# A change to a kernel

A Trainium2 kernel in raw Bass. Each change is traced through the code before it is run; then its result is given, and at the end why.

## The inputs

From the reference program:

~~~python
D_MODEL = 1024
BATCH = 1
SEQ = 256
DEPTH = 1
DEC_BATCH = 1
DEC_SEQ = 64
PAST_LEN = 512
CHUNK = 64
EPS = 1e-6
D_S5 = 512
S5_GROUP = 16
S5_GROUPS = D_S5 // S5_GROUP
S5_STATE = 64
ML_HEADS = 4
ML_HEAD_DIM = 128
D_ML = ML_HEADS * ML_HEAD_DIM
N_EXPERTS = 32
TOP_K = 4
D_FF = 1024
SWIGLU_LIMIT = 7.0
SWIGLU_ALPHA = 1.702
MOE_BLOCK = 128
D_IN = D_S5 + 4 * D_ML + 2 * ML_HEADS + 2 * D_MODEL
kernel_name = 'hybrid_s5_mlstm_moe_stream_step'
~~~

The reference program's inputs, by name, type and shape:

~~~text
x_prompt: float32 [1, 256, 1024]
x_sample: float32 [1, 64, 1024]
state_s5_re: float32 [1, 1, 32, 64]
state_s5_im: float32 [1, 1, 32, 64]
state_ml_C: float32 [1, 1, 4, 128, 128]
state_ml_n: float32 [1, 1, 4, 128]
state_ml_m: float32 [1, 1, 4]
norm_mix: float32 [1, 1024]
w_in: float32 [1, 1024, 4616]
b_ig: float32 [1, 4]
b_fg: float32 [1, 4]
s5_a_re: float32 [1, 32, 64]
s5_a_im: float32 [1, 32, 64]
s5_log_dt: float32 [1, 32]
s5_b_re: float32 [1, 32, 64, 16]
s5_b_im: float32 [1, 32, 64, 16]
s5_c_re: float32 [1, 32, 16, 64]
s5_c_im: float32 [1, 32, 16, 64]
s5_d: float32 [1, 512]
w_s5_glu: float32 [1, 512, 2048]
ml_gn: float32 [1, 512]
w_ml_out: float32 [1, 512, 1024]
w_out: float32 [1, 1024, 1024]
norm_moe: float32 [1, 1024]
w_router: float32 [1, 1024, 32]
b_router: float32 [1, 32]
w_gate_up: float32 [1, 32, 1024, 2048]
b_gate_up: float32 [1, 32, 2048]
w_down: float32 [1, 32, 1024, 1024]
b_down: float32 [1, 32, 1024]
norm_final: float32 [1024]
~~~

## The kernel

This version passes the check below. Parts that the changes do not touch are left out, as marked.

~~~python
from contextlib import ExitStack
import numpy as np
import concourse.bass as bass
from concourse import mybir
P = 128
ALU = mybir.AluOpType
ACT = mybir.ActivationFunctionType
AX_X = mybir.AxisListType.X
F32 = mybir.dt.float32
BF16 = mybir.dt.bfloat16
I32 = mybir.dt.int32
U32 = mybir.dt.uint32
D = 1024
DK = D // P
TP, TS = 256, 64
T = TP + TS
TILES = [(0, 128), (128, 128), (256, 64)]
# ... lines 18 to 22 left out
H, HD = 4, 128
NE, TOPK, FF = 32, 4, 1024
FK = FF // P
SLOT = 64
MAXB = -(-T // SLOT)
# ... lines 28 to 41 left out
CHUNK = 2048
# ... lines 43 to 64 left out
def hybrid_stream_step(nc, a, out):
    with ExitStack() as ctx:
# ... lines 67 to 69 left out
        def S(name):
            if name not in sems:
                sems[name] = ctx.enter_context(nc.semaphore(name))
            return sems[name]
# ... lines 74 to 76 left out
            def start(self, ins):
                self.count += 1
                ins.then_inc(self.sem, 1)
# ... lines 80 to 84 left out
        FIRST = CHUNKS * CHUNK
        big = sb("big", [P, FIRST + 3 * DK * T + 4 * T])
        ring, after = big[:, 0:FIRST], big[:, FIRST:]
        m2 = sb("m2", [P, 12288])
        acc = sb("acc", [P, 3, D])
        uT = sb("uT", [P, 4, T])
        bgu3 = sb("bgu3", [P, 2 * FF], BF16)
# ... lines 92 to 94 left out
        tab = sb("tab", [P, NE, 6])
# ... lines 96 to 99 left out
        psum = ctx.enter_context(nc.psum_tensor("psum", [P, 8, 512], F32))
        PJ = [psum[:, 0], psum[:, 1], psum[:, 4], psum[:, 5]]
        GB, UB, DB, HB, XB, PTB, CB = 0, 1, 2, 3, 4, 5, 6
        XT = (2, 6, 4)
        ident = cst[:, C_ID:C_ID + P]
        ones = cst[:, C_ONE:C_ONE + P]
        def flat(t):
            n = len(t.shape)
            if n == 2:
                return t[:, :]
            names = " ".join("abcde"[:n - 1])
            return t.rearrange(f"p {names} -> p ({names})")
        def cut(ap, *dims):
            names = "abcde"[:len(dims)]
            return ap.rearrange(f"p ({' '.join(names)}) -> p {' '.join(names)}", **dict(zip(names, dims)))
        gates = cut(after[:, 0:2 * DK * T], 2, DK, T)
        xnT = cut(after[:, 2 * DK * T:3 * DK * T], DK, T)
        oT = cut(after[:, 3 * DK * T:], 4, T)
        class Space:
            def __init__(self, buf, start=0, end=None):
                self.buf, self.at, self.end = buf, start, end or buf.shape[1]
            def take(self, *dims):
                n = int(np.prod(dims))
                self.at += n
                assert self.at <= self.end
                return cut(self.buf[:, self.at - n:self.at], *dims) if len(dims) > 1 else self.buf[:, self.at - n:self.at]
        r = Space(ring)
# ... lines 127 to 131 left out
        WORK = r.at
# ... lines 133 to 136 left out
        WORK_END = r.at
        qT, kT, vT = r.take(4, T), r.take(4, T), r.take(4, T)
        wg = r.take(DK, 36)
        cst2 = r.take(C_ALL - C_KEEP)
        w = Space(ring, WORK, WORK_END)
        bnat, bpad = w.take(2, NJ, S5C), w.take(2, NJ, 32)
        cnat, cpad = w.take(2, 4, S5P), w.take(2, 4, 2, S5P)
        w = Space(ring, WORK, WORK_END)
        num = w.take(H, HD + 1)[0:CH]
        hn = w.take(H, HD)[0:CH]
        vw = w.take(H, HD + 1)[0:CH]
        w = Space(ring)
# ... lines 149 to 155 stand in the diff
        vecs = w.take(P)[0:16]
        c0n = w.take(H, P)
        n0n = w.take(P)[0:H]
        gS, gM = gates[:, 0], gates[:, 1]
        wr = cut(m2[:, 0:3 * CHUNK], 3, CHUNK)
        w = Space(m2, 3 * CHUNK)
        xn = w.take(3, D)
        w = Space(m2, 3 * CHUNK)
        ttmp = [w.take(NJ // 2, P), w.take(NJ // 2, P)]
        btmp2 = w.take(4, NJ, S5C)
        w = Space(m2, 3 * CHUNK)
        kn = w.take(NC, H, HD)[0:CH]
        WT_AT = w.at
        wt = w.take(H, NC, CH)[0:CH]
        cn = w.take(2, H, HD + 1)
        cn0 = w.take(H, HD + 1)
        gtmp = [m2[:, m2.shape[1] - T:], m2[:, WT_AT:WT_AT + T]]
# ... lines 173 to 178 stand in the diff
        pw = w.take(3, P)
        pt = w.take(T)
        cur = w.take(6)
        csel = w.take(SLOT // 2).bitcast(BF16)[0:3 * NE]
# ... lines 183 to 194 stand in the diff
        brt = flat(oT[:, :, :])[:, D:D + NE]
        wrt = cut(flat(uT[:, :, :])[:, D:4 * T], DK, NE)
        w = Space(sm)
# ... lines 198 to 205 left out
        top = [(w.take(NE), w.take(8), w.take(8).bitcast(U32), w.take(16)) for _ in TILES]
        msk = w.take(3, NE)
        tk = w.take(NE)
        (R_IG, R_LF, R_B, R_M, R_A, R_AL, R_WI, R_WE) = range(8)
        rows = [oT[0:H, k, :] for k in range(4)]
        rows += [flat(cn)[0:H, k * T:(k + 1) * T] for k in range(3)]
        rows.insert(R_M, rm[:, :])
        def by_chunk(k):
            return cut(rows[k], NC, CH)
# ... lines 215 to 221 left out
        for g in range(18):
            c = 256 * g if g < 10 else GATE0 + 2 * H + 256 * (g - 10)
            groups.append([(DK, 0, w_in[:, :, c:c + 256])])
        for g in range(4):
            groups.append([(4, 0, w_glu[:, :, 256 * g:256 * g + 256]),
                           (4, 256, w_glu[:, :, D + 256 * g:D + 256 * g + 256])])
        for g in range(2):
            groups.append([(4, 0, w_ml[:, :, 512 * g:512 * g + 512])])
        for g in range(4):
            groups.append([(DK, 0, w_out[:, :, 256 * g:256 * g + 256])])
        landed, total = [], [0, 0, 0]
        for g, dmas in enumerate(groups):
# ... lines 234 to 257 left out
        for c in range(NC):
            plan[ML_AT + 2 * c].append(("chunk", c))
            plan[ML_AT + 2 * c].append(("group_root", c))
            plan[ML_AT + 2 * c + (2 if c < NCP else 3)].append(("turn", c))
# ... lines 262 to 272 left out
        def expert_chunk(eng, turn_, r, c):
            e, k = turn_ * TURN + r, slot(r, c)
            dst = big[:, k * CHUNK:(k + 1) * CHUNK]
            if c < GU_CHUNKS:
# ... lines 277 to 284 stand in the diff
            for i, (t0, n) in enumerate(TILES):
                sp.dma_start(acc[0:n, i, :], x_rows[i]).then_inc(S(f"x_landed{i}"), 16)
# ... lines 287 to 290 left out
            for g, dmas in enumerate(groups):
                if g >= 3:
                    sp.wait_ge(S("group_used"), g - 2)
                for kk, c0, src in dmas:
                    dst = cut(wr[:, g % 3], kk, CHUNK // kk)[:, :, c0:c0 + src.shape[2]]
                    sp.dma_start(dst, src).then_inc(S(f"slot_landed{g % 3}"), 16)
                if g == 0:
                    for n, x in ((A_RE, a["s5_a_re"][0]), (A_IM, a["s5_a_im"][0]), (H0R, a["state_s5_re"][0, 0]), (H0I, a["state_s5_im"][0, 0])):
                        sp.dma_start(prm[:, n, :], by_tile(x)).then_inc(S("prm_landed"), 16)
# ... lines 300 to 307 stand in the diff
                    sp.wait_ge(S("co_read"), 4)
                    for i, (t0, n) in enumerate(TILES):
                        sp.dma_start(acc[0:n, i, :], x_rows[i]).then_inc(S("res_landed"), 16)
                    sp.dma_start(nmb, a["norm_moe"][0:1, :].to_broadcast([P, D])).then_inc(S("res_landed"), 16)
# ... lines 312 to 319 stand in the diff
                if g >= 24:
# ... lines 321 to 331 stand in the diff
                expert_chunk(sp, 0, 1, c)
            sp.wait_ge(S("cum_ready"), 1)
            def load_expert(turn_, r, peeled=False):
                e = turn_ * TURN + r
                if r != 1 or not peeled:
                    before = sp.value_load(cum[0:1, bass.ds(e - 1, 1)], min_val=0, max_val=NE * MAXB)
                    for c in range(RING - CHUNKS):
                        sp.wait_ge(S("chunks_used"), before * CHUNKS + (c + 2 * CHUNKS - RING + 1))
                        expert_chunk(sp, turn_, r, c)
                before = sp.value_load(cum[0:1, bass.ds(e, 1)], min_val=1, max_val=NE * MAXB)
                for c in range(RING - CHUNKS, CHUNKS):
                    sp.wait_ge(S("chunks_used"), before * CHUNKS + (c + CHUNKS - RING + 1))
# ... lines 344 to 349 left out
            for i, (t0, n) in enumerate(TILES):
# ... lines 351 to 354 left out
        def _(pe):
            def turn(dst, src, n):
                return pe.transpose(dst, src, ident[0:n, 0:n])
# ... lines 358 to 362 left out
            def project(j, g, kk, rhs, col):
# ... lines 364 to 366 left out
                w = cut(wr[:, g % 3], kk, CHUNK // kk)
# ... lines 368 to 370 left out
            def group_used(j):
                pe.wait_ge(S("pj_done"), j + 1)
                pe.sem_inc(S("group_used"), 1)
# ... lines 374 to 383 left out
            def state_in(_):
# ... lines 385 to 387 left out
                turn(psum[:, 7, 0:H], n0n, H).then_inc(S("setup_turned"), 1)
# ... lines 389 to 496 left out
            def states_out(s):
# ... lines 498 to 502 left out
                turn(psum[0:H, 7, 0:P], cn[:, s, :, HD], P).then_inc(S("co_done"), 1)
# ... lines 504 to 515 left out
            turn(psum[:, 0, 0:16], vecs, 16).then_inc(S("vcT"), 1)
# ... lines 517 to 544 left out
            for i in range(8):
                j = T_ML + i
                project(j, G_ML + i // 4, 4, oT, (i % 4) * P)
# ... lines 548 to 551 left out
            for g in range(G_OUT, G_OUT + 4):
                pe.wait_ge(S(f"slot_landed{g % 3}"), landed[g])
                for i, (t0, n) in enumerate(TILES):
                    pe.wait_ge(S(f"pj_free{j % 2}"), last_read(j))
                    for k in range(DK):
                        mm = pe.matmul(bank(j)[0:n, 0:256], gS[:, k, t0:t0 + n], cut(wr[:, g % 3], DK, 256)[:, k, :],
                                       start=(k == 0), stop=(k == DK - 1))
# ... lines 559 to 561 left out
            def rows_turned(i):
                t0, n = TILES[i]
                pe.wait_ge(S("xm_ready"), i + 1)
                for k in range(DK):
                    mm = turn(psum[:, XT[i] + k // 4, (k % 4) * P:(k % 4) * P + n], xm[i][0:n, k * P:(k + 1) * P], n)
                mm.then_inc(S("xmT"), 1)
            def logits(i):
# ... lines 569 to 576 stand in the diff
            pe.wait_ge(S("wrt_landed"), 32)
            logits(0)
            rows_turned(2)
            logits(1)
            logits(2)
            for i, (t0, n) in enumerate(TILES):
                pe.wait_ge(S("mask_ready"), i + 1)
# ... lines 584 to 590 stand in the diff
            mm.then_inc(S("ranks"), 1)
# ... lines 592 to 601 stand in the diff
                if i == 0:
                    pe.wait_ge(S("osb_ready"), g + 1)
                    pe.wait_ge(S("pt_ready"), g + 1)
                pe.wait_ge(S("added"), 6 * g + (2 * i + 2))
                pe.sem_inc(S("combine_go"), 1)
                for hf in range(2):
                    s64 = slice(SLOT * hf, SLOT * hf + SLOT)
# ... lines 609 to 615 stand in the diff
                e = turn_ * TURN + r
                first = pe.value_load(cum[0:1, bass.ds(e, 1)], min_val=0, max_val=NE * MAXB)
                end = pe.value_load(cum[0:1, bass.ds(e + 1, 1)], min_val=1, max_val=NE * MAXB)
                with pe.Fori(first, end) as g:
                    pe.wait_ge(S("gu_read"), 2 * g + 2)
                    pe.wait_ge(S("xe_ready"), g + 1)
                    for c in range(GU_CHUNKS):
                        pe.wait_ge(S(f"w_landed{slot(r, c)}"), 16 * loads(turn_, r, c))
                        for gu in range(2):
                            for hf in range(2):
                                base = slot(r, c) * CHUNK + gu * FF + hf * 512
                                mm = pe.matmul(psum[SLOT * hf:SLOT * hf + SLOT, GB + gu, :], xeT[:, c, :], big[:, base:base + 512],
                                               start=(c == 0), stop=(c == GU_CHUNKS - 1), skip_group_check=True)
# ... lines 629 to 631 left out
                        if c == 6:
                            pe.wait_ge(S("csel_ready"), g + 1)
                            for gu in range(2):
                                for hf in range(2):
                                    base = gu * FF + hf * 512
                                    pe.matmul(psum[SLOT * hf:SLOT * hf + SLOT, GB + gu, :], csel, bgu3[0:3 * NE, base:base + 512],
                                              start=False, stop=False, skip_group_check=True)
                    pe.wait_ge(S("pw_ready"), g + 1)
                    for i, (t0, n) in enumerate(TILES):
                        mm = turn(psum[:, PTB, t0:t0 + n], pw[0:n, i, :], n)
                    mm.then_inc(S("pt_done"), 1)
                    gather(g + 1)
# ... lines 644 to 650 stand in the diff
                        mm = pe.matmul(psum[SLOT * hf:SLOT * hf + SLOT, DB, :], csel, bd3[:, hf * 512:(hf + 1) * 512],
                                       start=True, stop=False, skip_group_check=True)
                    mm.then_inc(S("csel_used"), 1)
                    for c in range(DN_CHUNKS):
# ... lines 655 to 660 left out
                        for k in range(2):
                            m, half = (2 * c + k) % 4, (2 * c + k) // 4
                            for hf in range(2):
                                base = k_down * CHUNK + k * D + hf * 512
                                mm = pe.matmul(psum[SLOT * hf:SLOT * hf + SLOT, DB, :], hT[:, m, half, :], big[:, base:base + 512],
                                               start=False, stop=(c == DN_CHUNKS - 1 and k == 1), skip_group_check=True)
# ... lines 667 to 674 left out
        def _(act):
            do = Order(act, "act_order")
            for i, (t0, n) in enumerate(TILES):
# ... lines 678 to 685 left out
            for k, x in enumerate((a["s5_c_re"][0], a["s5_c_im"][0])):
                act.dma_start(cnat[:, k], x.rearrange("g c s -> (g c) s").rearrange("(q r) s -> r q s", r=P)).then_inc(S("cnat_landed"), 16)
            for k, x in enumerate((a["s5_b_re"][0], a["s5_b_im"][0])):
# ... lines 689 to 701 left out
            def evac(j, dst, func=ACT.Copy, scale=1.0):
                act.wait_ge(S("pj_done"), j + 1)
                nc.scalar.activation(dst, bank(j)[:, 0:T], func, scale=scale).then_inc(S(f"pj_free{j % 2}"), 1)
            def publish(j, name):
                act.wait_ge(S("pj_free0"), j // 2 + 1)
                act.wait_ge(S("pj_free1"), (j + 1) // 2)
                act.sem_inc(S(name), 1)
            def gate_rows(_):
# ... lines 710 to 713 left out
                act.sem_inc(S("gate_rows"), 1)
                act.wait_ge(S("fabs"), 1)
                do(nc.scalar.activation(rows[R_A], rows[R_B], ACT.Exp, scale=-1.0))
                nc.scalar.activation(rows[R_AL], rows[R_A], ACT.Ln, bias=1.0).then_inc(S("softplus"), 1)
            def state_in(_):
                act.wait_ge(S("setup_turned"), SETUP_STATE)
                do(nc.scalar.copy(cn0[:, :, 0:HD], cut(psum[:, 6, :], H, HD)))
                nc.scalar.copy(cn0[:, :, HD], psum[:, 7, 0:H]).then_inc(S("setup_read"), 1)
            def c_matrix(_):
                act.wait_ge(S("setup_turned"), SETUP_C)
                do(nc.scalar.copy(flat(ctt[:, 0]), psum[:, 6, :]))
                nc.scalar.mul(flat(ctt[:, 1]), psum[:, 7, :], -1.0).then_inc(S("setup_read"), 1)
            def b_matrix(_):
# ... lines 727 to 730 left out
                act.sem_inc(S("setup_read"), 1)
# ... lines 732 to 735 left out
            def row_columns(_):
# ... lines 737 to 739 left out
                nc.scalar.copy(flat(dec), psum[:, 3, 0:H * NC]).then_inc(S("cols_ready"), 1)
# ... lines 741 to 743 left out
            def natural(c):
                for i in (2 * c, 2 * c + 1):
# ... lines 746 to 748 left out
                    dst = kn[:, c] if i % 2 == 0 else vn[:, c, :, 0:HD]
                    nc.scalar.copy(dst, cut(psum[0:CH, 6 + i % 2, :], H, HD)).then_inc(S("nat_read"), 1)
# ... lines 751 to 753 left out
            def states_out(s):
                act.wait_ge(S("co_done"), s + 1)
                nc.scalar.copy(flat(stage[s][0]), psum[:, 6, :]).then_inc(S("co_read"), 1)
                nc.scalar.copy(stage[s][1], psum[0:H, 7, 0:P]).then_inc(S("co_read"), 1)
# ... lines 758 to 771 left out
            for j in range(T_GLU):
# ... lines 773 to 783 left out
                elif j < 20:
                    if j == 16:
                        act.wait_ge(S("dm_done"), H)
                    evac(j, oT[:, j - 16, :], ACT.Sigmoid)
# ... lines 788 to 805 left out
            for i in range(16):
# ... lines 807 to 811 left out
                        act.wait_ge(S("glu_done"), i // 2 - 1)
                    evac(j, gtmp[i // 2 % 2], ACT.Sigmoid)
# ... lines 814 to 827 stand in the diff
            def root(i):
                n = TILES[i][1]
                act.wait_ge(S("x1_ready"), i + 1)
                nc.scalar.activation(rest[0:n, i, :], acc[0:n, i, :], ACT.Square, accum_out=st[0:n, i:i + 1]).then_inc(S("ss"), 1)
# ... lines 832 to 834 left out
            for i, (t0, n) in enumerate(TILES):
# ... lines 836 to 839 left out
                nc.scalar.copy(parts[0:n, 0, i, :], xm[i][0:n, :]).then_inc(S("hi_ready"), 1)
                if i > 0:
                    middle(i - 1, P)
# ... lines 843 to 849 stand in the diff
            with act.Fori(0, NE) as e:
                first = act.value_load(cum[0:1, bass.ds(e, 1)], min_val=0, max_val=NE * MAXB)
                end = act.value_load(cum[0:1, bass.ds(e + 1, 1)], min_val=1, max_val=NE * MAXB)
                with act.Fori(first, end) as g:
                    act.wait_ge(S("gu_read"), 2 * g + 3)
                    nc.scalar.activation(sg, gm, ACT.Sigmoid, scale=ALPHA).then_inc(S("sg_ready"), 1)
                    act.wait_ge(S("turned"), 2 * g + 1)
                    nc.scalar.activation(flat(hT[:, 0:2]), psum[:, HB, 0:2 * P], ACT.Copy).then_inc(S("lo_ready"), 1)
# ... lines 858 to 861 left out
            for i, (t0, n) in enumerate(TILES):
# ... lines 863 to 867 left out
        def angles(eng, do, part):
            js = slice(part * NJ // 2, (part + 1) * NJ // 2)
            c, s, tmp = ct[:, js, :], sn[:, js, :], ttmp[part]
# ... lines 871 to 873 left out
            while m < TP:
                cm = c[:, :, m - 1:m].to_broadcast([P, NJ // 2, m])
                sm_ = s[:, :, m - 1:m].to_broadcast([P, NJ // 2, m])
                old, new = slice(0, m), slice(m, 2 * m)
# ... lines 878 to 880 left out
                do(eng.tensor_tensor(c[:, :, new], c[:, :, new], tmp[:, :, 0:m], ALU.subtract))
                do(eng.tensor_tensor(tmp[:, :, 0:m], c[:, :, old], sm_, ALU.mult))
                do(eng.tensor_tensor(s[:, :, new], s[:, :, new], tmp[:, :, 0:m], ALU.add))
                m *= 2
            do.start(eng.tensor_copy(c[:, :, TP:T], c[:, :, 0:TS]))
            do(eng.tensor_copy(s[:, :, TP:T], s[:, :, 0:TS]))
        @block.gpsimd
        def _(pool):
# ... lines 889 to 897 left out
            pool.sem_inc(S("cpad_ready"), 1)
# ... lines 899 to 902 left out
            pool.sem_inc(S("table_ready"), 1)
            def s5_in(j):
# ... lines 905 to 916 left out
                do(tt(hh[:, o, 0, :], hh[:, o, 0, :], ptmp[:, 0, :], ALU.subtract))
                tt(hh[:, o, 1, :], hh[:, o, 1, :], ptmp[:, 1, :], ALU.add).then_inc(S("h_ready"), 1)
# ... lines 919 to 931 left out
            steps = dict(s5_in=s5_in, chunk=chunk)
            for j in range(T_ML):
# ... lines 934 to 964 stand in the diff
            def first_rest(i):
                n = TILES[i][1]
                pool.wait_ge(S("hi_ready"), i + 1)
                nc.gpsimd.tensor_tensor(rest[0:n, i, :], xm[i][0:n, :], parts[0:n, 0, i, :], ALU.subtract).then_inc(S("rest"), 1)
            first_rest(0)
            for i, (t0, n) in enumerate(TILES):
                if i < 2:
# ... lines 972 to 978 stand in the diff
            pool.sem_inc(S("pt_ready"), 1)
            pool.wait_ge(S("cum_ready"), 1)
            with pool.Fori(0, NE) as e:
                first = pool.value_load(cum[0:1, bass.ds(e, 1)], min_val=0, max_val=NE * MAXB)
                end = pool.value_load(cum[0:1, bass.ds(e + 1, 1)], min_val=1, max_val=NE * MAXB)
                pool.wait_ge(S("cur_set"), first + e + 1)
                pool.sem_inc(S("pool_go"), 1)
                nc.gpsimd.tensor_copy(cur[:, 0:3], tab[:, bass.ds(e, 1), 0:3].rearrange("p a b -> p (a b)")).then_inc(S("cur_set"), 1)
                with pool.Fori(first, end) as g:
# ... lines 988 to 990 left out
                    pool.sem_inc(S("pool_go"), 1)
                    for i in range(3):
                        ts(pb[:, i, :], cst[:, C_SLOT:C_SLOT + SLOT], cur[:, i:i + 1], None, ALU.is_equal).then_inc(S("pool_p"), 1)
                    pool.wait_ge(S("pool_p"), 3 * g + 3)
                    pool.sem_inc(S("p_ready"), 1)
                    pool.wait_ge(S("sel_ready"), 3)
                    pool.wait_ge(S("csel_used"), g + 1)
                    pool.sem_inc(S("pool_go"), 1)
                    nc.gpsimd.tensor_copy(csel, sel[:, bass.ds(e, 1), :].rearrange("p a b -> p (a b)")).then_inc(S("csel_ready"), 1)
                    pool.wait_ge(S("gates_tab"), 1)
                    pool.wait_ge(S("pool_pw"), 3 * g + 3)
                    pool.sem_inc(S("pool_go"), 1)
                    nc.gpsimd.tensor_copy(cur[:, 3:6], tab[:, bass.ds(e, 1), 3:6].rearrange("p a b -> p (a b)")).then_inc(S("gates_in"), 1)
                    pool.wait_ge(S("gates_in"), g + 1)
                    pool.wait_ge(S("pt_done"), g + 1)
                    pool.sem_inc(S("pool_go"), 1)
# ... lines 1007 to 1010 left out
                    pool.sem_inc(S("pw_ready"), 1)
                    ts(cur[:, 0:3], cur[:, 0:3], float(SLOT), None, ALU.subtract).then_inc(S("cur_set"), 1)
            pool.sem_inc(S("p_ready"), 1)
        @block.vector
        def _(dve):
            v = nc.vector
            do = Order(dve, "dve_order")
            def inverse_rms(i, n, k):
                dve.wait_ge(S("ss"), 3 * k + i + 1)
                v.tensor_scalar(st[0:n, 3 + i:4 + i], st[0:n, i:i + 1], 1.0 / D, EPS, ALU.mult, ALU.add).then_inc(S("ms"), 1)
# ... lines 1021 to 1029 left out
            for i, (t0, n) in enumerate(TILES):
                dve.wait_ge(S("xT"), i + 1)
                src = cut(flat(psum[:, 2 + 2 * i:4 + 2 * i, :]), DK, P)[:, :, 0:n]
# ... lines 1033 to 1038 left out
            v.tensor_tensor(cut(q(X0), 2, S5P), cut(q(A_RE), 2, S5P), dt, ALU.mult).then_inc(S("dar"), 1)
# ... lines 1040 to 1048 left out
            dve.sem_inc(S("reduced"), 1)
# ... lines 1050 to 1065 left out
            dve.sem_inc(S("prm_ready"), 1)
            def s5_columns(_):
                dve.wait_ge(S("prmT"), 1)
                v.tensor_copy(flat(pcol), psum[:, 2, 0:7 * NJ]).then_inc(S("pcol_ready"), 1)
# ... lines 1070 to 1080 left out
                dve.sem_inc(S("bpad_ready"), 1)
            def tables(_):
                angles(v, do, 0)
                dve.sem_inc(S("table_ready"), 1)
            def gate_rows(_):
# ... lines 1086 to 1101 left out
                dve.sem_inc(S("wexp"), 1)
            def state_in(_):
                pass
            def decay_matrix(h):
                dve.wait_ge(S("dm_done"), h + 1)
                mask = cst2[0:CH, C_CAUSAL - C_KEEP:C_CAUSAL - C_KEEP + CH][:, None, :].to_broadcast([CH, NC, CH])
                v.tensor_tensor(wt[:, h], cut(psum[0:CH, 6 + h % 2, 0:T], NC, CH), mask, ALU.add).then_inc(S("dm_read"), 1)
            def s5_in(j):
# ... lines 1110 to 1130 left out
                dve.sem_inc(S("g_ready"), 1)
            def s5_out(t):
# ... lines 1133 to 1135 left out
                dve.sem_inc(S("y_read"), 1)
            def scores(h):
                dve.wait_ge(S("sc_done"), h + 1)
                dve.wait_ge(S("wt_ready"), h + 1)
                v.tensor_tensor(flat(wt[:, h]), psum[0:CH, 6 + h % 2, 0:T], flat(wt[:, h]), ALU.mult).then_inc(S("st_ready"), 1)
# ... lines 1141 to 1144 left out
            def chunk(c):
# ... lines 1146 to 1156 left out
                dve.sem_inc(S("cn_ready"), 1)
# ... lines 1158 to 1167 left out
                dve.sem_inc(S("num_read"), 1)
# ... lines 1169 to 1181 left out
                v.tensor_scalar(d4, mv[0:CH, :, 1], EPS, None, ALU.add).then_inc(S("var_ready"), 1)
# ... lines 1183 to 1185 left out
                for h in range(H):
                    do.start(v.tensor_scalar(hn[:, h, :], hn[:, h, :], mv[0:CH, h, 0:1], s4[:, h:h + 1], ALU.subtract, ALU.mult))
                do.wait()
                dve.sem_inc(S("hn_ready"), 1)
            def turn(c):
                dve.wait_ge(S("hT_done"), c + 1)
                for h in range(H):
                    o = oT[:, h, c * CH:(c + 1) * CH]
                    do.start(v.scalar_tensor_tensor(out=o, in0=psum[:, 2, h * CH:(h + 1) * CH], scalar=vc[:, 12 + h:13 + h],
                                                    in1=o, op0=ALU.mult, op1=ALU.mult))
                do.wait()
                dve.sem_inc(S("hT_read"), 1)
            steps = dict(s5_columns=s5_columns, gate_rows=gate_rows, tables=tables, decay_matrix=decay_matrix,
                         s5_in=s5_in, s5_out=s5_out, scores=scores, chunk=chunk, turn=turn)
# ... lines 1200 to 1213 left out
                if j >= T_GLU and j % 2 == 1:
                    glu((j - T_GLU) // 2)
# ... lines 1216 to 1221 stand in the diff
                v.tensor_tensor(gtmp[i % 2], bank(j)[:, 0:T], gM[:, i, :], ALU.mult).then_inc(S(f"pj_free{j % 2}"), 1)
                dve.wait_ge(S(f"pj_free{j % 2}"), j // 2 + 1)
                v.tensor_tensor(gS[:, i, :], gS[:, i, :], gtmp[i % 2], ALU.add).then_inc(S("mix_ready"), 1)
            dve.wait_ge(S("res_landed"), 64)
            def turned_rows(i):
                t0, n = TILES[i]
                dve.wait_ge(S("xmT"), i + 1)
                src = cut(flat(psum[:, XT[i]:XT[i] + 2, :]), DK, P)[:, :, 0:n]
                v.tensor_copy(xnT[:, :, t0:t0 + n], src).then_inc(S("xmT_ready"), 1)
            def residual(gg, i):
                n = TILES[i][1]
# ... lines 1233 to 1235 left out
                v.tensor_tensor(x, x, bank(j)[0:n, 0:256], ALU.add).then_inc(S(f"pj_free{j % 2}"), 1)
# ... lines 1237 to 1240 left out
            for i, (t0, n) in enumerate(TILES):
                residual(3, i)
                dve.sem_inc(S("x1_ready"), 1)
# ... lines 1244 to 1251 left out
            turned_rows(2)
            exps = cst[:, C_EXP:C_EXP + NE]
# ... lines 1254 to 1261 stand in the diff
                    dve.wait_ge(S("logits"), i + 1)
                    do.start(v.tensor_tensor(lg, psum[0:n, i, 0:NE], brt[0:n, :], ALU.add))
                do.wait()
                for i in group:
                    n, lg, t8, i8, f8 = of(i)
                    do.start(v.max(t8, lg))
                do.wait()
                for i in group:
                    n, lg, t8, i8, f8 = of(i)
                    do.start(v.max_index(i8, t8, lg))
                do.wait()
                for i in group:
                    n, lg, t8, i8, f8 = of(i)
                    do.start(v.tensor_copy(f8[:, 0:TOPK], i8[:, 0:TOPK]))
                do.wait()
                for k in range(TOPK):
                    for i in group:
                        n, lg, t8, i8, f8 = of(i)
                        m = msk[0:n, i, :]
                        if k == 0:
                            do.start(v.tensor_scalar(m, exps[0:n, :], f8[:, 0:1], None, ALU.is_equal))
                        else:
                            do.start(v.scalar_tensor_tensor(out=m, in0=exps[0:n, :], scalar=f8[:, k:k + 1], in1=m,
                                                            op0=ALU.is_equal, op1=ALU.add))
                    do.wait()
                dve.sem_inc(S("mask_ready"), len(group))
                for i in group:
# ... lines 1289 to 1297 stand in the diff
            for b in range(2, MAXB):
                do(v.scalar_tensor_tensor(out=cumf[:, (b - 1) % 2, 1:], in0=cnt, scalar=float(b * SLOT), in1=cumf[:, b % 2, 1:],
                                          op0=ALU.is_gt, op1=ALU.add))
            do(v.tensor_tensor_scan(cumf[:, 2, 1:], ones[0:1, 0:NE], cumf[:, (MAXB - 2) % 2, 1:], 0.0, ALU.mult, ALU.add))
# ... lines 1302 to 1308 stand in the diff
                for k in range(TOPK):
                    dst = tk[0:n, :] if k else lg
                    do(v.tensor_scalar(dst, exps[0:n, :], f8[:, k:k + 1], f8[:, 11 + k:12 + k], ALU.is_equal, ALU.mult))
                    if k:
                        do(v.tensor_tensor(lg if k < TOPK - 1 else tab[0:n, :, 3 + i], lg, tk[0:n, :], ALU.add))
            dve.sem_inc(S("gates_tab"), 1)
            def x_columns(g):
                dve.wait_ge(S("gathered"), g + 2)
                v.tensor_copy(flat(xeT), psum[:, XB, :]).then_inc(S("xe_ready"), 1)
            def add(g, i):
                n = TILES[i][1]
                dve.wait_ge(S("combined"), 3 * g + (i + 1))
                for hf in range(2):
                    x = acc[0:n, i, hf * 512:(hf + 1) * 512]
                    v.tensor_tensor(x, x, psum[0:n, CB + hf, :], ALU.add).then_inc(S("added"), 1)
            x_columns(0)
            with dve.Fori(0, NE) as e:
                first = dve.value_load(cum[0:1, bass.ds(e, 1)], min_val=0, max_val=NE * MAXB)
                end = dve.value_load(cum[0:1, bass.ds(e + 1, 1)], min_val=1, max_val=NE * MAXB)
                with dve.Fori(first, end) as g:
                    for i in range(3):
                        add(g, i)
                    dve.wait_ge(S("chunks_used"), CHUNKS * g + (CHUNKS + GU_CHUNKS))
                    v.tensor_scalar(gm, psum[:, GB, :], LIMIT, None, ALU.min).then_inc(S("gu_read"), 1)
                    v.tensor_scalar(um, psum[:, UB, :], LIMIT, -LIMIT, ALU.min, ALU.max).then_inc(S("gu_read"), 1)
                    dve.wait_ge(S("sg_ready"), g + 1)
# ... lines 1335 to 1341 stand in the diff
                    dve.wait_ge(S("turned"), 2 * g + 2)
                    v.tensor_copy(flat(hT[:, 2:4]), psum[:, UB, 0:2 * P]).then_inc(S("hi_copied"), 1)
            blocks = dve.value_load(cum[0:1, NE:NE + 1], min_val=1, max_val=NE * MAXB)
            dve.wait_ge(S("nfb_landed"), 16)
            def last_adds(i):
                add(blocks, i)
                dve.wait_ge(S("added"), 6 * blocks + (2 * i + 4))
                dve.sem_inc(S("acc_ready"), 1)
            last_adds(0)
            last_adds(1)
            for i, (t0, n) in enumerate(TILES):
# ... lines 1353 to 1357 left out
_INS = ["x_prompt", "x_sample", "state_s5_re", "state_s5_im", "state_ml_C", "state_ml_n", "state_ml_m",
        "norm_mix", "w_in", "b_ig", "b_fg", "s5_a_re", "s5_a_im", "s5_log_dt", "s5_b_re", "s5_b_im",
        "s5_c_re", "s5_c_im", "s5_d", "w_s5_glu", "ml_gn", "w_ml_out", "w_out", "norm_moe", "w_router",
        "b_router", "w_gate_up", "b_gate_up", "w_down", "b_down", "norm_final"]
_STATES = [(1, 1, S5G, S5P), (1, 1, S5G, S5P), (1, 1, H, HD, HD), (1, 1, H, HD), (1, 1, H)]
_OUTS = [(1, TP, D), (1, TS, D)] + _STATES + _STATES
def kernel(**inputs):
# ... lines 1365 to 1374 left out
    outs = [nc.dram_tensor(f"out_{i}_dram", s, F32, kind="ExternalOutput").ap() for i, s in enumerate(_OUTS)]
# ... lines 1376 to 1378 left out
~~~

## The check

Each version is built for the chip and then run in the instruction-level simulator with its race detector on. The run must end, and the outputs must be finite and agree with the reference within bounds. A version can fail by a data race, a semaphore race, a deadlock, NaN or inf, wrong values, a read of memory that it has not written, or a refusal by the build. The simulator fills memory that was never written with NaN and refuses most reads of bytes that still belong to an earlier tile.

## Change 1, to the kernel above

~~~diff
--- before.py
+++ after.py
@@ -149,7 +149,10 @@
         stage = [(w.take(H, HD), w.take(HD)[0:H]) for _ in range(2)]
         stage5 = w.take(4, P)[0:NJ]
         BGS = 5
-        bgs = ring[0:3 * NE, BGS * CHUNK:(BGS + 1) * CHUNK]
+        NB = (2 * FF + D) // 4
+        w = Space(ring, BGS * CHUNK, (BGS + 1) * CHUNK)
+        bias = w.take(NB)
+        bias3 = [w.take(NB // 2).bitcast(BF16) for _ in range(3)]
         w = Space(flat(gates[:, :, :, :]))
         prm = w.take(20, P)[0:NJ]
         (A_RE, A_IM, H0R, H0I, DAI, RED, MAG, COS, SIN, FR, FI, X0, X1, X2, DEN, LDT) = range(16)
@@ -173,6 +176,7 @@
         vn = cut(flat(acc[:, :, :])[0:CH, 0:NC * H * (HD + 1)], NC, H, HD + 1)
         w = Space(m2, 0, 3 * CHUNK)
         gm, um, sg, hm = w.take(512), w.take(512), w.take(512), w.take(512)
+        hm = cut(hm, 2, P, 2)
         osb = w.take(512)
         xeT, hT = w.take(DK, SLOT), w.take(4, 2, SLOT)
         pb = cut(w.take(96).bitcast(BF16), 3, SLOT)
@@ -183,12 +187,12 @@
         w = Space(m2, 3 * CHUNK)
         parts = cut(w.take(3 * 3 * D // 2).bitcast(BF16), 3, 3, D)
         nmb = w.take(D)
+        PARTS = [(q, i, P) for i in range(2) for q in range(3)] + [(0, 2, P), (2, 2, TS)]
         rest = cut(m2[:, CHUNK:CHUNK + 3 * D], 3, D)
         square2 = cut(m2[:, 0:3 * D], 3, D)
         bd3 = cut(w.take(D // 2).bitcast(BF16), 1, D)[0:3 * NE, 0]
         nfb = nmb
         sel = cut(flat(uT[:, :, :])[:, 0:NE * SLOT // 2].bitcast(BF16), NE, SLOT)[0:3 * NE]
-        bdn = flat(oT[:, :, :])[0:3 * NE, 0:D]
         w = Space(flat(gates[:, :, :, :]), DK * T)
         xm01 = w.take(2, D)
         xm = [xm01[:, 0], xm01[:, 1], flat(gates[:, :, :, :])[:, 0:D]]
@@ -277,8 +281,7 @@
                 src = a["w_gate_up"][0, bass.ds(e, 1), c * P:(c + 1) * P, :].rearrange("a p n -> p (a n)")
             else:
                 row = 2 * (c - GU_CHUNKS) * P
-                src = a["w_down"][0, bass.ds(e, 1), row:row + 2 * P, :].rearrange("a (k p) n -> p (a k) n", p=P)
-                dst = cut(dst, 2, D)
+                src = a["w_down"][0, bass.ds(e, 1), row:row + 2 * P, :].rearrange("a (p k) n -> p (a k n)", k=2)
             eng.dma_start(dst, src).then_inc(S(f"w_landed{k}"), 16)
         @block.sync
         def _(sp):
@@ -300,8 +303,10 @@
                     sp.dma_start(prm[:, LDT, 0:2], a["s5_log_dt"][0].rearrange("(j g) -> j g", g=2)).then_inc(S("prm_landed"), 16)
                 if g == 20:
                     sp.wait_ge(S("y_done"), 4)
-                    for q in range(3):
-                        sp.dma_start(bgs[q * NE:(q + 1) * NE, :], a["b_gate_up"][0]).then_inc(S("bgs_landed"), 16)
+                    for q in range(4):
+                        r32 = slice(q * NE, (q + 1) * NE)
+                        sp.dma_start(bias[r32, 0:512], a["b_gate_up"][0][:, q * 512:(q + 1) * 512]).then_inc(S("bias_landed"), 16)
+                        sp.dma_start(bias[r32, 512:NB], a["b_down"][0][:, q * 256:(q + 1) * 256]).then_inc(S("bias_landed"), 16)
                 if g == 23:
                     sp.wait_ge(S("hT_read"), NC)
                     sp.wait_ge(S("cn_ready"), NC)
@@ -312,8 +317,6 @@
                 if g == 25:
                     sp.wait_ge(S("pj_done"), T_OUT)
                     sp.dma_start(brt, a["b_router"][0:1, :].to_broadcast([P, NE])).then_inc(S("wrt_landed"), 16)
-                    for q in range(3):
-                        sp.dma_start(bdn[q * NE:(q + 1) * NE, :], a["b_down"][0]).then_inc(S("bdn_landed"), 16)
                 if g == 23:
                     sp.wait_ge(S("pj_done"), T_ML)
                     sp.dma_start(wrt, a["w_router"][0].rearrange("(k p) e -> p k e", p=P)).then_inc(S("wrt_landed"), 16)
@@ -321,11 +324,10 @@
                     sp.wait_ge(S("states_stored"), 160)
                     for c in ((0, 1, 2), (3, 4, 6), (7, 8, 9), (10, 11))[g - 24]:
                         expert_chunk(sp, 0, 0, c)
-            sp.wait_ge(S("bgu_split"), 1)
+            sp.wait_ge(S("bias_placed"), 24 * 16)
             expert_chunk(sp, 0, 0, BGS)
             sp.wait_ge(S("xm_ready"), 3)
             sp.dma_start(nfb, a["norm_final"].rearrange("(a d) -> a d", a=1).to_broadcast([P, D])).then_inc(S("nfb_landed"), 16)
-            sp.wait_ge(S("parts_ready"), 1)
             sp.wait_ge(S("rest"), 3)
             sp.wait_ge(S("logits"), 3)
             for c in range(RING - CHUNKS):
@@ -569,8 +571,9 @@
                 t0, n = TILES[i]
                 pe.wait_ge(S("xmT_ready"), i + 1)
                 for k in range(DK):
-                    mm = pe.matmul(psum[0:n, i, 0:NE], xnT[:, k, t0:t0 + n], wrt[:, k, :],
-                                   start=(k == 0), stop=(k == DK - 1))
+                    for at in range(0, P, n):
+                        mm = pe.matmul(psum[at:at + n, i, 0:NE], xnT[:, k, t0:t0 + n], wrt[:, k, :],
+                                       start=(k == 0), stop=(k == DK - 1), skip_group_check=True)
                 mm.then_inc(S("logits"), 1)
             rows_turned(0)
             rows_turned(1)
@@ -584,7 +587,9 @@
                 for b in range(i + 1):
                     nb = TILES[b][1]
                     before = cst[0:nb, C_TRI:C_TRI + n] if b == i else ones[0:nb, 0:n]
-                    pe.matmul(psum[0:n, 4, i * NE:(i + 1) * NE], before, msk[0:nb, b, :], start=(b == 0), stop=(b == i))
+                    for at in range(0, P, n):
+                        pe.matmul(psum[at:at + n, 4, i * NE:(i + 1) * NE], before, msk[0:nb, b, :],
+                                  start=(b == 0), stop=(b == i), skip_group_check=True)
             for b in range(3):
                 nb = TILES[b][1]
                 mm = pe.matmul(psum[0:1, 3, 0:NE], ones[0:nb, 0:1], msk[0:nb, b, :], start=(b == 0), stop=(b == 2))
@@ -592,10 +597,9 @@
             def gather(g):
                 pe.wait_ge(S("p_ready"), g + 1)
                 for k in range(DK):
-                    for i in range(3):
-                        for q in range(3):
-                            mm = pe.matmul(psum[:, XB, k * SLOT:(k + 1) * SLOT], parts[:, q, i, k * P:(k + 1) * P], pb[:, i, :],
-                                           start=(i == 0 and q == 0), stop=(i == 2 and q == 2))
+                    for n, (q, i, rows_) in enumerate(PARTS):
+                        mm = pe.matmul(psum[:, XB, k * SLOT:(k + 1) * SLOT], parts[0:rows_, q, i, k * P:(k + 1) * P], pb[0:rows_, i, :],
+                                       start=(n == 0), stop=(n == len(PARTS) - 1))
                 mm.then_inc(S("gathered"), 1)
             def combine(g, i):
                 t0, n = TILES[i]
@@ -609,7 +613,9 @@
                     mm = pe.matmul(psum[0:n, CB + hf, :], pt[s64, t0:t0 + n], osb[s64, :], start=True, stop=True)
                 mm.then_inc(S("combined"), 1)
             pe.wait_ge(S("sel_ready"), 3)
-            pe.wait_ge(S("parts_ready"), 4)
+            pe.wait_ge(S("parts_ready"), 3)
+            pe.wait_ge(S("mid_ready"), 4)
+            pe.wait_ge(S("bias_placed"), 24 * 16)
             gather(0)
             pe.wait_ge(S("cum_ready"), 1)
             def expert(turn_, r):
@@ -644,7 +650,7 @@
                     pe.wait_ge(S("hm_ready"), g + 1)
                     pe.wait_ge(S("lo_ready"), g + 1)
                     for m in range(4):
-                        mm = turn(psum[:, (HB, UB)[m // 2], m % 2 * P:(m % 2 + 1) * P], hm[:, m * P:(m + 1) * P], P)
+                        mm = turn(psum[:, (HB, UB)[m // 2], m % 2 * P:(m % 2 + 1) * P], hm[:, m // 2, :, m % 2], P)
                         if m % 2 == 1:
                             mm.then_inc(S("turned"), 1)
                     for hf in range(2):
@@ -814,14 +820,29 @@
                 for step, n in plan[j]:
                     if step in steps:
                         steps[step](n)
+            act.wait_ge(S("bias_landed"), 8 * 16)
+            nc.scalar.copy(bias3[0], bias).then_inc(S("bias_hi"), 1)
+            for k in (1, 2):
+                act.wait_ge(S("bias_rest"), k)
+                nc.scalar.copy(bias3[k], bias).then_inc(S("bias_hi"), 1)
+            act.wait_ge(S("bias_hi"), 3)
+            for k in range(3):
+                for q in range(4):
+                    act.dma_start(bgu3[k * NE:(k + 1) * NE, q * 512:(q + 1) * 512],
+                                  bias3[k][q * NE:(q + 1) * NE, 0:512]).then_inc(S("bias_placed"), 16)
             act.wait_ge(S("mix_ready"), 8)
+            for k in range(3):
+                for q in range(4):
+                    act.dma_start(bd3[k * NE:(k + 1) * NE, q * 256:(q + 1) * 256],
+                                  bias3[k][q * NE:(q + 1) * NE, 512:NB]).then_inc(S("bias_placed"), 16)
             for q in range(3):
                 r32 = slice(q * NE, (q + 1) * NE)
                 nc.scalar.copy(sel[r32], ident[r32, r32][:, :, None].to_broadcast([NE, NE, SLOT])).then_inc(S("sel_ready"), 1)
             def middle(i, n):
                 act.wait_ge(S("rest"), i + 1)
                 nc.scalar.copy(parts[0:n, 1, i, :], rest[0:n, i, :]).then_inc(S("mid_ready"), 1)
-            act.wait_ge(S("zeros_set"), 1)
+                if n < P:
+                    nc.scalar.copy(parts[n:P, 0, i, :], rest[0:n, i, :]).then_inc(S("mid_ready"), 1)
             def root_table():
                 do(nc.scalar.activation(st[0:1, 12:13], ones[0:1, 0:1], ACT.Sqrt))
             root_table()
@@ -843,7 +864,7 @@
             middle(2, TS)
             for i, (t0, n) in enumerate(TILES):
                 act.wait_ge(S("top_ready"), i + 1)
-                _, t8, _, f8 = (x[0:n] for x in top[i])
+                _, t8, _, f8 = top[i]
                 nc.scalar.activation(f8[:, 4:8], t8[:, 0:4], ACT.Exp, bias=f8[:, 8:9], accum_out=f8[:, 9:10]).then_inc(S("top_exp"), 1)
             act.wait_ge(S("cum_ready"), 1)
             nc.scalar.preload_act_table(ACT.Sigmoid)
@@ -934,31 +955,10 @@
                 for step, n in plan[j]:
                     if step in steps:
                         steps[step](n)
-            pool.wait_ge(S("bgs_landed"), 48)
-            do(nc.gpsimd.tensor_copy(bgu3[0:3 * NE, :], bgs))
-            for q in (1, 2):
-                for part in range(1, q + 1):
-                    r32 = slice(q * NE, (q + 1) * NE)
-                    do(nc.gpsimd.tensor_tensor(bgs[r32], bgs[r32], bgu3[r32], ALU.subtract))
-                    do(nc.gpsimd.tensor_copy(bgu3[r32], bgs[r32]))
-            pool.sem_inc(S("bgu_split"), 1)
             pool.wait_ge(S("cn_ready"), NC)
             pool.wait_ge(S("hT_read"), NC)
             pool.wait_ge(S("co_read"), 4)
             pool.wait_ge(S("mix_ready"), 8)
-            for q in range(3):
-                do(nc.gpsimd.memset(parts[64:128, q, 2, :], 0.0))
-            pool.sem_inc(S("zeros_set"), 1)
-            do(nc.gpsimd.memset(tab[:, :, :], 0.0))
-            pool.sem_inc(S("zeros_set"), 1)
-            pool.wait_ge(S("bdn_landed"), 48)
-            do(nc.gpsimd.tensor_copy(bd3, bdn))
-            for q in (1, 2):
-                for part in range(1, q + 1):
-                    r32 = slice(q * NE, (q + 1) * NE)
-                    do(nc.gpsimd.tensor_tensor(bdn[r32], bdn[r32], bd3[r32], ALU.subtract))
-                    do(nc.gpsimd.tensor_copy(bd3[r32], bdn[r32]))
-            pool.sem_inc(S("parts_ready"), 1)
             for name, n in (("cur_set", 1), ("added", 2), ("gu_read", 2), ("lo_ready", 1), ("hi_copied", 1), ("gathered", 1),
                             ("pt_done", 1), ("pool_pw", 3), ("csel_used", 1), ("chunks_used", CHUNKS)):
                 pool.sem_inc(S(name), n)
@@ -972,7 +972,8 @@
                     first_rest(i + 1)
                 pool.wait_ge(S("mid_ready"), i + 1)
                 nc.gpsimd.tensor_tensor(parts[0:n, 2, i, :], rest[0:n, i, :], parts[0:n, 1, i, :], ALU.subtract).then_inc(S("parts_ready"), 1)
-            pool.wait_ge(S("parts_ready"), 4)
+            pool.wait_ge(S("parts_ready"), 3)
+            pool.wait_ge(S("mid_ready"), 4)
             pool.wait_ge(S("group_used"), 28)
             do(nc.gpsimd.memset(pt, 0.0))
             pool.sem_inc(S("osb_ready"), 1)
@@ -1216,6 +1217,9 @@
             dve.wait_ge(S("glu_done"), 8)
             for i in range(DK):
                 j = T_ML + i
+                if i in (2, 4):
+                    dve.wait_ge(S("bias_hi"), i // 2)
+                    v.tensor_tensor(bias, bias, bias3[i // 2 - 1], ALU.subtract).then_inc(S("bias_rest"), 1)
                 dve.wait_ge(S("pj_done"), j + 1)
                 if i > 1:
                     dve.wait_ge(S("mix_ready"), i - 1)
@@ -1254,8 +1258,7 @@
             do(v.memset(cumf[:, 2, 0:1], 0.0))
             dve.wait_ge(S("wrt_landed"), 32)
             def of(i):
-                n = TILES[i][1]
-                return [n] + [x[0:n] for x in top[i]]
+                return [P] + list(top[i])
             for group in ((0,), (1, 2)):
                 for i in group:
                     n, lg, t8, i8, f8 = of(i)
@@ -1289,9 +1292,8 @@
                     n, lg, t8, i8, f8 = of(i)
                     v.tensor_scalar(f8[:, 8:9], t8[:, 0:1], -1.0, None, ALU.mult).then_inc(S("top_ready"), 1)
             dve.wait_ge(S("ranks"), 1)
-            dve.wait_ge(S("zeros_set"), 2)
-            for i, (t0, n) in enumerate(TILES):
-                do.start(v.scalar_tensor_tensor(out=tab[0:n, :, i], in0=psum[0:n, 4, i * NE:(i + 1) * NE], scalar=1.0, in1=msk[0:n, i, :],
+            for i in range(3):
+                do.start(v.scalar_tensor_tensor(out=tab[:, :, i], in0=psum[:, 4, i * NE:(i + 1) * NE], scalar=1.0, in1=msk[:, i, :],
                                                 op0=ALU.add, op1=ALU.mult))
             cnt = psum[0:1, 3, 0:NE]
             do(v.tensor_scalar(cumf[:, 0, 1:], cnt, float(SLOT), 1.0, ALU.is_gt, ALU.add))
@@ -1302,7 +1304,7 @@
             do(v.tensor_copy(cum[:, :], cumf[:, 2, :]))
             dve.sem_inc(S("cum_ready"), 1)
             for i, (t0, n) in enumerate(TILES):
-                lg, t8, i8, f8 = (x[0:n] for x in top[i])
+                n, lg, t8, i8, f8 = of(i)
                 dve.wait_ge(S("top_exp"), i + 1)
                 do(v.reciprocal(f8[:, 10:11], f8[:, 9:10]))
                 do(v.tensor_scalar(f8[:, 11:15], f8[:, 4:8], f8[:, 10:11], None, ALU.mult))
@@ -1335,7 +1337,7 @@
                     v.tensor_tensor(sg, gm, sg, ALU.mult).then_inc(S("swished"), 1)
                     dve.wait_ge(S("swished"), g + 1)
                     dve.wait_ge(S("gu_read"), 2 * g + 4)
-                    v.scalar_tensor_tensor(out=hm, in0=um, scalar=1.0, in1=sg, op0=ALU.add, op1=ALU.mult).then_inc(S("hm_ready"), 1)
+                    v.scalar_tensor_tensor(out=flat(hm), in0=um, scalar=1.0, in1=sg, op0=ALU.add, op1=ALU.mult).then_inc(S("hm_ready"), 1)
                     dve.wait_ge(S("pt_done"), g + 2)
                     v.tensor_copy(pt, psum[:, PTB, 0:T]).then_inc(S("pt_ready"), 1)
                     x_columns(g + 1)
~~~

### Trace

1. Hunks in order.
 - `bgs` gives way to `bias` (768 fp32) and three `bias3` bf16 views in ring chunk 5.
 - `hm` is reshaped to [P,2,P,2].
 - `PARTS` is new and `bdn` is gone.
 - `w_down` is loaded by row pairs.
 - sp loads the biases in 8 DMAs on `bias_landed`, and its waits `bgu_split` and `parts_ready` go.
 - Logits and ranks of tile 2 are also written to PSUM partitions 64:128 (banks 2 and 4).
 - `gather` walks `PARTS`.
 - PE waits become `parts_ready` 3, `mid_ready` 4 and `bias_placed` 384.
 - ACT splits the biases with DVE (`bias_hi`, `bias_rest`) and places them by DMA. `middle` copies a second time for tile 2, and the `zeros_set` wait goes.
 - Pool loses both splits and the memsets.
 - The DVE router chain runs on 128 rows.

2. Space and source of `bias`. `NB` = 3072/4 = 768. The takes are 768 + 3*384 = 1920 of 2048 columns, so the assert holds. Rows q*32+e, q = 0..3, cover 128 partitions. Columns 0:512 hold `b_gate_up[e, q*512:]` and 512:768 hold `b_down[e, q*256:]`; every byte is written. The old write used 96 partitions of the same chunk behind the same `sp.wait_ge(S("y_done"), 4)`. The S5 tensors' declarations that fill the chunk are left out; the columns written do not grow.

3. Split handshake. ACT waits `bias_landed` 128 = 8*16, copies `bias3[0]`, and `bias_hi`=1. DVE at i=2 waits 1, subtracts in place, and `bias_rest`=1. ACT copies `bias3[1]`, `bias_hi`=2. DVE at i=4 waits 2, subtracts, `bias_rest`=2. ACT copies `bias3[2]`, `bias_hi`=3. Each in-place write follows the completed read, and each copy follows the completed write. The DVE inputs share start partition 0, so the different-quadrant hang on the Trainium skill's VectorE page cannot arise.

4. Can this cycle? DVE at i=2 needs ACT past its 16 GLU projections. DVE has already waited `glu_done` 8, so nothing in that ACT loop needs the DVE loop now running. `bias_landed` needs sp at g=20, which needs `group_used` 18 and `y_done`, both earlier. ACT reaches `mix_ready` 8 only after its part of the split. No cycle.

5. Placement. ACT waits `bias_hi` 3 before any DMA reads `bias3`. There are 12 DMAs to `bgu3` and 12 to `bd3`, 24*16 = 384, the only value waited on. The Trainium skill's DMA page warns that partial counts on a shared semaphore prove nothing; the full sum does. sp overwrites chunk 5 and PE reads the tables only after 384. Rows k*32+e, columns q*512 and q*256, match the old layouts.

6. Does a `bd3` DMA hit live data? In `m2`, parts is 6144..10752, `nmb` ends at 11776, and `bd3` is 11776..12288. `gtmp[0]` is 11968..12288, an overlap. The DMAs are issued after `act.wait_ge(S("mix_ready"), 8)`, and the eighth increment follows the last gtmp read. `cn0` ends at 6144+2560+1280+1032+516 = 11532, below it. Closed.

7. The removed `zeros_set` 1 also ordered ACT's writes to `parts` after `cn_ready`, `hT_read` and `co_read`, since `parts` covers `kn`, `wt` and part of `cn`. Is that lost? sp at g=23 waits all three before the DMAs that raise `res_landed`. DVE waits `res_landed` 64 before the residuals, and ACT's root waits `x1_ready`. The wait in front of the hi copy is left out, but the copy reads `xm`, which descends from those residuals. The order stands.

8. sp's removed `parts_ready` 1 protected `bdn` in `oT`; that buffer no longer exists. The later chunk loads still wait `rest` 3 and `logits` 3, covering `xm` and `xnT`.

9. Logits of tile 2: n=64, `at` = 0 and 64. The output at 64 sits in quadrants 2 and 3 of bank 2, the first in quadrants 0 and 1. The Trainium skill's PSUM page makes the start flag clear one bank by the written quadrants, so the two interleaved groups do not wipe each other. Bank 2 held the rows of tile 0; `xmT_ready` orders that read earlier. Ranks in bank 4 behave likewise, and `logits(2)` waited `xmT_ready` 3. Only `msk[0:64]` of tile 2 enters sums, so counts are not doubled.

10. Full-row reads on DVE. `brt` is broadcast to 128 rows, and PSUM rows 64:128 of bank 2 are now written. `t8`, `i8`, `f8` and `msk` therefore get all rows, and so does the ACT exp. `tab[:, :, 0:3]` and `tab[0:n, :, 3+i]` with n=128 cover the whole of `tab`, replacing the memset. No unwritten byte is read.

11. Gather of tile 2. `pb` rows 64+x now equal rows x. `PARTS` takes `(0,2,P)`: hi in rows 0:64 and, from `parts[n:P, 0, i, :]`, mid in rows 64:128; then `(2,2,TS)` adds low. The sum is hi+mid+low, each once. `parts[64:128, 1:3, 2]` is unwritten but unread. Eight matmuls run with start at 0 and stop at 7. For the combine, `pw[0:n]` uses 64 rows, so duplicates do not return.

12. `mid_ready` counts 1, 2, 3, 4. Pool at i=2 waits 3, the increment of the `parts[0:64,1,2]` copy; ACT is strict FIFO. PE and Pool wait 4 before reading parts or overwriting `rest` with `pt`. `parts_ready` now totals 3, matching. The cross-half copy, input at partition 0 and output at 64, spans 64 partitions from aligned starts; the Trainium skill does not forbid it.

13. Down projection. The weight at partition p, chunk c, half k is row 256c+2p+k. The transpose of `hm[:, m // 2, :, m % 2]` puts 512*half + 256*(m//2) + 2p + m%2 at partition p. c=0,k=1: m=1, 2p+1. c=1,k=0: m=2, 256+2p. c=3,k=1: m=3, half=1, 768+2p+1. All agree. `flat(hm)` restores 512 columns for DVE.

14. Weighing. No fault is found. The riskiest access is the bf16 table placement into `bd3` over `gtmp[0]`, closed by `act.wait_ge(S("mix_ready"), 8)`; next is the extra PSUM half of tile 2, closed by quadrant separation. What remains is left-out lines around chunk 5 and operand legality of the shifted ACT copy. The forecast is a pass.

Verdict before the run: it passes the check (chance of passing: 84 in 100).

### Result

The version passed the check. It also gave the right result on a Trainium2 chip.

## Why change 1 passed

A near version failed with a data race:

~~~text
RaceCondition: Single-core race (core 0)
WRITE(m2) without proper synchronization with prior op READ(m2) which is Activation instruction #172, but this WRITE is only synchronized with Activation instructions through #171.
Prior Instruction I-3316 : ACT TensorCopy out=[dt.bfloat16@m2_set+1587200:[[24576, 64], [1, 1024]]] in=[dt.float32@m2_set+4096:[[12288, 64], [1, 1024]]]  update:S[mid_ready]++1
Current Instruction I-3754 :  PL Memset wait:S[group_used]>=28 out=[dt.float32@m2_set+4064:[[12288, 128], [1, 320]]] mode=Const constant=0  update:S[pool_order]++1
~~~

From that version to this one:

~~~diff
--- before.py
+++ after.py
@@ -974,4 +974,5 @@
                 nc.gpsimd.tensor_tensor(parts[0:n, 2, i, :], rest[0:n, i, :], parts[0:n, 1, i, :], ALU.subtract).then_inc(S("parts_ready"), 1)
             pool.wait_ge(S("parts_ready"), 3)
+            pool.wait_ge(S("mid_ready"), 4)
             pool.wait_ge(S("group_used"), 28)
             do(nc.gpsimd.memset(pt, 0.0))
~~~

The place where the near version breaks is where `rest`, `pt` and the extra mid copy meet in `m2`. `rest` starts at column `CHUNK` = 2048, so its tile 2 holds 4096..5120; `pt` holds 4064..4384, so `do(nc.gpsimd.memset(pt, 0.0))` overwrites columns 4096..4384 of it.

`middle(2, TS)` now reads that tile twice. The new copy `nc.scalar.copy(parts[n:P, 0, i, :], rest[0:n, i, :])` makes `mid_ready` 4. The low subtraction waits `mid_ready` 3 only, so `parts_ready` 3 covers the first copy, not the second. The line that closes this is Pool's `pool.wait_ge(S("mid_ready"), 4)` before the memset.

The near version lacks that one line. Its message pairs I-3316, the ACT read of 64 rows at column 4096 with `mid_ready`++, and I-3754, the Pool memset at column 4064 over 320 columns, and says the write is synchronized with Activation only through #171, while the read is #172.

The deciding rule comes from the code and the message: with no barrier between, an engine's write needs a wait that reaches another engine's last read of the same bytes. On a chip the near version's race is not run.

The trace in hindsight. The forecast was right. Step 12 decided it: `mid_ready` reaches 4, and "PE and Pool wait 4 before reading parts or overwriting `rest` with `pt`", exactly the near version's fault. Recounted and standing: 768+3*384 = 1920, 24*16 = 384, `cn0` end 11532, eight matmuls per k, and row 768+2p+1.

Step 14 names the `bd3` write over `gtmp[0]` as riskiest; the near version shows the `pt` memset failing without its wait, which step 12 had closed.

Step 7 rests partly on the left-out wait before the hi copy, and step 2 on left-out S5 declarations around chunk 5. The passing run settles both for the simulator; the chip result shows the shifted ACT copy ran right there.

To carry over. When a change adds a second read of a scratch buffer after the read that later waits were counted for, check that, with no barrier between, every other engine reusing those bytes has a wait that reaches the new read, such as one for the new, higher semaphore count, or for a signal sent behind such a wait.
